# A change to a kernel

A Trainium2 kernel in raw Bass. Each change is traced through the code before it is run; then its result is given, and at the end why.

## The inputs

From the reference program:

~~~python
D_MODEL = 1024
BATCH = 1
SEQ = 512
DEPTH = 2
DEC_BATCH = 8
DEC_SEQ = 1
PAST_LEN = 4096
PAGE_SIZE = 128
N_MIXERS = 2
N_RET_LAYERS = (DEPTH + N_MIXERS - 1) // N_MIXERS
N_GDN_LAYERS = DEPTH // N_MIXERS
RET_HEADS = 4
RET_DK = D_MODEL // RET_HEADS
RET_DV = 2 * RET_DK
RET_IN = 2 * RET_HEADS * RET_DK + 2 * RET_HEADS * RET_DV
RET_CHUNK = 64
ROPE_BASE = 10000.0
GDN_HEADS = 8
GDN_DK = 128
GDN_DV = 128
GDN_QKV = GDN_HEADS * (2 * GDN_DK + GDN_DV)
GDN_IN = GDN_QKV + GDN_HEADS * GDN_DV + 2 * GDN_HEADS
CONV_W = 4
GDN_CHUNK = 64
D_FF = 2816
EPS = 1e-6
kernel_name = 'retention_gdn_macaron_decode_step'
_drawn_inputs = setup_inputs
def setup_inputs(seed: int = 0) -> dict:
    key = jax.random.key(seed)
    ks = jax.random.split(key, 17)
    f32 = jnp.float32
    def nrm(k, shape, scale):
        return jax.random.normal(k, shape, f32) * scale
    x_prompt = nrm(ks[0], (BATCH, SEQ, D_MODEL), 1.0)
    x_sample = nrm(ks[1], (DEC_BATCH, DEC_SEQ, D_MODEL), 1.0)
    state_ret = nrm(ks[2], (N_RET_LAYERS, DEC_BATCH, RET_HEADS, RET_DK, RET_DV), 1.0)
    state_gdn = nrm(ks[3], (N_GDN_LAYERS, DEC_BATCH, GDN_HEADS, GDN_DK, GDN_DV), 0.5)
    state_gdn_conv = nrm(ks[4], (N_GDN_LAYERS, DEC_BATCH, CONV_W - 1, GDN_QKV), 1.0)
    norm_g = 1.0 + nrm(ks[5], (DEPTH, 3, D_MODEL), 0.05)
    ffn_gu = nrm(ks[6], (DEPTH, 2, D_MODEL, 2 * D_FF), D_MODEL ** -0.5)
    ffn_down = nrm(ks[7], (DEPTH, 2, D_FF, D_MODEL), D_FF ** -0.5)
    ret_w_in = nrm(ks[8], (N_RET_LAYERS, D_MODEL, RET_IN), D_MODEL ** -0.5)
    ret_w_out = nrm(ks[9], (N_RET_LAYERS, RET_HEADS * RET_DV, D_MODEL), (RET_HEADS * RET_DV) ** -0.5)
    gdn_w_in = nrm(ks[10], (N_GDN_LAYERS, D_MODEL, GDN_IN), D_MODEL ** -0.5)
    gdn_conv_w = nrm(ks[11], (N_GDN_LAYERS, CONV_W, GDN_QKV), CONV_W ** -0.5)
    gdn_a_log = jnp.log(jax.random.uniform(ks[12], (N_GDN_LAYERS, GDN_HEADS), f32, 1.0, 16.0))
    dt = jnp.exp(jax.random.uniform(ks[13], (N_GDN_LAYERS, GDN_HEADS), f32, math.log(1e-3), math.log(1e-1)))
    gdn_dt_bias = dt + jnp.log(-jnp.expm1(-dt))
    gdn_norm_w = 1.0 + nrm(ks[14], (N_GDN_LAYERS, GDN_DV), 0.05)
    gdn_w_out = nrm(ks[15], (N_GDN_LAYERS, GDN_HEADS * GDN_DV, D_MODEL), (GDN_HEADS * GDN_DV) ** -0.5)
    final_g = 1.0 + nrm(ks[16], (D_MODEL,), 0.05)
    return {'x_prompt': x_prompt, 'x_sample': x_sample, 'state_ret': state_ret, 'state_gdn': state_gdn,
            'state_gdn_conv': state_gdn_conv, 'norm_g': norm_g, 'ffn_gu': ffn_gu, 'ffn_down': ffn_down,
            'ret_w_in': ret_w_in, 'ret_w_out': ret_w_out, 'gdn_w_in': gdn_w_in, 'gdn_conv_w': gdn_conv_w,
            'gdn_a_log': gdn_a_log, 'gdn_dt_bias': gdn_dt_bias, 'gdn_norm_w': gdn_norm_w,
            'gdn_w_out': gdn_w_out, 'final_g': final_g}
def setup_inputs(seed=0):
    import zlib
    import numpy as np
    out = dict(_drawn_inputs(seed))
    spreads = {}
    factors = {'gdn_norm_w': 2.707}
    for name, (base, spread) in spreads.items():
        noise = np.random.default_rng([zlib.crc32(name.encode()), seed]).standard_normal(out[name].shape)
        drawn = base * np.exp(spread * noise) if base else spread * noise
        out[name] = __import__('jax').numpy.asarray(drawn.astype(out[name].dtype))
    for name, factor in factors.items():
        out[name] = (out[name] * factor).astype(out[name].dtype)
    return out
~~~

## The kernel

This version passes the check below. Parts that the changes do not touch are left out, as marked.

~~~python
from contextlib import ExitStack
import concourse.bass as bass
from concourse import mybir
F32 = mybir.dt.float32
F32R = mybir.dt.float32r
ALU = mybir.AluOpType
ACT = mybir.ActivationFunctionType
P = 128
D, SEQ, DEC = 1024, 512, 8
KT = D // P
NTOK = SEQ + DEC
HALF = NTOK // 2
# ... lines 13 to 19 left out
LOW = 32
# ... lines 21 to 26 left out
    def did(self, name):
        assert self.names[self.seen % len(self.names)] == name, (name, self.names[self.seen % len(self.names)])
        self.seen += 1
        return 1
# ... lines 31 to 40 left out
GH, GG, GC, LV = 8, 4, 4, 6
# ... lines 42 to 49 left out
def pairs(before, level, late, samples=None, early={}, norm={}):
    out = []
    for p in range(2):
        both = (2 * p, 2 * p + 1)
        extra = lambda at_: norm.get(at_, "").split() if p else []
        out += extra("start")
        for i, group in enumerate(before):
            for c in both:
                out += [f"{n}.{c}" for n in group.split()]
                out += extra(f"before{i}.{c}")
        for l in range(1, LV + 1):
            for group in level:
                if group == "a" and l == LV:
                    out += extra("last level")
                for c in both:
                    out += [f"{n}{l - (n == 'b')}.{c}" for n in group.split() if not (l == 1 and n == "b")]
                    if group == "a" and l in early and c % 2 == 0:
                        out += [f"os{GC * p + b}" for b in early[l]]
            if samples and l in samples:
                out += [f"{n}{p}" for n in samples[l][0].split()]
                out += [f"{n}{GC * p + b}" for b in samples[l][1] for n in samples[l][2].split()]
            out += extra(f"level{l}")
        for group in late:
            for c in both:
                for n in group.split():
                    out += [f"{n}.{c}"] + extra(f"{n}.{c}")
    return " ".join(out)
# ... lines 77 to 80 left out
PRE_A = Steps("e na beta ebc cd kd ea")
TURN_AFTER = {n: n - 1 for n in range(1, 13)}
LENGTH_AFTER = {n: n - 2 for n in range(2, 10)}
SPREAD_AFTER = {12: [0], 13: [1, 2, 3], 14: [4, 5, 6, 7]}
GDN_T = Steps(" ".join([
    "ct", " ".join((f"cs{TURN_AFTER[n]} " if n in TURN_AFTER else "") + (f"ln{LENGTH_AFTER[n]} " if n in LENGTH_AFTER else "")
                   + " ".join(f"bc{m}" for m in SPREAD_AFTER.get(n, [])) for n in range(16)),
    pairs(["br kt vt kk", "qk mt"], ["b t", "a"], ["u wk", "w o s"],
          early={3: (0,), 5: (2,)}, samples={1: ("r", (), ""), 2: ("", (0, 1), "wr"), 3: ("", (1,), "os"), 4: ("", (2, 3), "wr"), 5: ("", (3,), "os")},
          norm={"before0.2": each(4, "nnA"), "last level": each(4, "nbA"), "w.2": "hu0", "s.2": "hu1", "w.3": "hu2"}),
# ... lines 91 to 101 stand in the diff
    pairs(["eb kb d1 kd vb", "d2", "mt"], ["b t"], ["u wk", "oc"],
          norm={"start": each(4, "sqA"), "before1.3": "sz rtA", "wk.2": "hiA0 hiA1"}),
    each(4, "sqB"), "rtB", each(4, "hiB")]))
GDN_P = Steps(" ".join([
    pairs(["n1"], ["l"], ["s2"], {2: ("", (0, 1), "se"), 4: ("", (2, 3), "se")})]))
class Phase:
    def __init__(self, kind, slots, units, cols, norm, index):
        self.per_slot, self.per_unit = max(slots, units) // slots, max(slots, units) // units
        self.kind, self.slots, self.units, self.cols, self.norm, self.index = kind, slots, units, cols, norm, index
    def slot_done(self, k):
# ... lines 112 to 144 left out
def build(nc, a, outs):
    with ExitStack() as ctx:
# ... lines 147 to 156 left out
        ident = sb("ident", [P, P])
        ones = sb("ones", [P, P])
# ... lines 159 to 162 left out
        sq = sb("sq", [P, 2, NTOK])
        rinv = sb("rinv", [P, NTOK])
        ps = ctx.enter_context(nc.psum_tensor("ps", [P, 8, 512], F32))
# ... lines 166 to 203 left out
        c_stored = sem("c_stored")
# ... lines 205 to 213 left out
        def heads(ap):
            return ap.rearrange("p (h o) -> p h o", o=1).broadcast_to([P, ap.shape[1], P])
        def every(ap):
            return ap.rearrange("p (o n) -> p o n", o=1).broadcast_to([P, GG, P])
        def blocks(ap, l, odd):
            return ap.rearrange("p (m two j) -> p m two j", two=2, j=2 ** l)[:, :, odd, :]
# ... lines 220 to 223 left out
        def spread(n):
            return gpick[:, n:n + 1].broadcast_to([LOW + GH, P])
        def by_two(bank):
            return ps[:, bank, :].rearrange("p (h n) -> p h n", h=2)
        def by_head(bank, n=P):
            return ps[:, bank, 0:GG * n].rearrange("p (h n) -> p h n", h=GG)
# ... lines 230 to 232 left out
        with ExitStack() as st:
# ... lines 234 to 257 left out
            with ExitStack() as scores:
                ktok = sb("ktok", [P, 4, RK], stack=scores)
                pt = sb("pt", [P, 1280], stack=scores)
            yl = sb("yl", [P, 4, NTOK], F32R, stack=st)
        with ExitStack() as st:
# ... lines 263 to 288 left out
            small = sb("small", [P, 7, 5, GH], stack=st)
# ... lines 290 to 306 left out
            with ExitStack() as sc:
                names = "d1 d2 eb kb kd vb m mt t1 la lb u".split()
                chain = [{n: sb(f"{n}_{x_}", [P, GG, P], stack=sc) for n in names} for x_ in range(2)]
                for ch in chain:
                    ch["dd"], ch["wk"] = ch["u"], ch["lb"]
        gsq, roots_o, rst_o = gk, gv[0:GH, 0, :], gyl[0:LOW + GH, 1, :]
        part = {"A": slice(0, 2 * P), "B": slice(2 * P, NTOK)}
        def weighed(b):
            return (sq[:, 0, 0:RV], sq[:, 1, 0:RV], ssq[:, 0:RV], spare[:] if b < RING else osum[:])[b % RING]
        def value_bank(b):
            return b if b < RING else 4 + b % 2
        wt = ssq[:, 0:GG * DEC].rearrange("p (h b) -> p h b", h=GG)
        dg = [sq[:, n, 0:GG * P].rearrange("p (h n) -> p h n", h=GG) for n in range(2)]
        ut, negup, biglo = (gcon[:, n * P:(n + 1) * P] for n in range(3))
# ... lines 321 to 333 left out
        def _(sp):
            sp.dma_start(ident[:], a["c_ident"]).then_inc(consts, 16)
# ... lines 336 to 394 left out
            for t0, t1 in Y_PARTS:
                sp.wait_ge(y_out, 2 * t1)
                for c in range(4):
                    sp.dma_start(outs[0][0, c * P:(c + 1) * P, t0 * P:t1 * P], y_tok[:, c, t0 * P:t1 * P]).then_inc(y_stored, 16)
# ... lines 399 to 401 left out
        def _(pool):
            nc.gpsimd.memset(ones[:], 1.0).then_inc(ones_set, 1)
            nc.gpsimd.memset(eps[:], EPS).then_inc(ones_set, 1)
            def sum_squares(m):
                if m:
                    pool.wait_ge(ssq_sum, m)
                for t in range(KT):
                    pool.wait_ge(x_sq, KT * m + t + 1)
                    if t == 0:
                        nc.gpsimd.tensor_copy(ssq[:], sq[:, t % 2, :]).then_inc(x_ssq, 1)
                    else:
                        pool.wait_ge(x_ssq, KT * m + t)
                        nc.gpsimd.tensor_tensor(ssq[:], ssq[:], sq[:, t % 2, :], ALU.add).then_inc(x_ssq, 1)
# ... lines 415 to 417 left out
            def ret_body(ph, h):
                def state(dram, b):
                    return dram[b, bass.ds(h, 1)].rearrange("h p t e -> p (h t) e")
                first = isinstance(h, int) and h == 0
# ... lines 422 to 436 left out
                for e in range(4):
                    pool.wait_ge(ret_a, RET_A(f"sq{e}", h))
# ... lines 439 to 474 left out
            def gdn_body(ph, g):
                T, V, A, Q = GDN_T, GDN_V, GDN_A, GDN_P
                h0 = g * GG
# ... lines 478 to 487 left out
                pool.wait_ge(gdn_a, A("cse2", g))
                cols = lambda o: o.rearrange("j (y n) -> j y n", y=3)[:, :, h0 * P:(h0 + GG) * P]
                pool.dma_start(cols(outs[4][0, 0]), c_out[0:3]).then_inc(c_stored, 16)
                for b in range(DEC):
                    pool.dma_start(cols(outs[7][0, b]), c_out[4 + 4 * b:7 + 4 * b]).then_inc(c_stored, 16)
                add = lambda o, i0, i1, op: nc.gpsimd.tensor_tensor(o, i0, i1, op)
                for p in range(2):
                    both = [(2 * p + x_, chain[x_]) for x_ in range(2)]
# ... lines 496 to 498 left out
                    for c, ch in both:
                        pool.wait_ge(gdn_v, V(f"dd.{c}", g))
                        if p == 0:
                            pool.wait_ge(c_stored, 144 * (g + 1))
                        add(ch["d1"][:], ch["dd"][:], every(biglo), ALU.add).then_inc(gdn_p, Q.did(f"n1.{c}"))
                    for l in range(1, LV + 1):
                        for c, ch in both:
                            if l < 3:
                                pool.wait_ge(gdn_v, V(f"m0.{c}" if l == 2 else f"L.{c}", g))
                            if l > 2:
                                pool.wait_ge(gdn_t, T(f"t{l - 2}.{c}", g))
                            add(ch["lb" if l % 2 else "la"][:], ch["d1"][:], every(levels[l]), ALU.mult).then_inc(gdn_p, Q.did(f"l{l}.{c}"))
                        if l in (2, 4):
                            for b in range(GC * p + l - 2, GC * p + l):
# ... lines 513 to 515 left out
                                add(mine, mine, heads(eab[:, 0, h0:h0 + GG, b]), ALU.mult).then_inc(gdn_p, Q.did(f"se{b}"))
                    for c, ch in both:
                        pool.wait_ge(gdn_v, V("s0" if c == 0 else f"S.{c - 1}", g))
                        add(gs2[:], gs[:], heads(cdrep[:, c, h0:h0 + GG]), ALU.mult).then_inc(gdn_p, Q.did(f"s2.{c}"))
                    for b in range(GC * p, GC * p + GC):
                        pool.wait_ge(gdn_v, V(f"sn{b}", g))
# ... lines 522 to 528 left out
                pool.wait_ge(gdn_v, V("S.3", g))
                pool.dma_start(outs[3][0, 0, h0:h0 + GG].rearrange("h p e -> p h e"), gs[:]).then_inc(gs_stored, 16)
# ... lines 531 to 556 left out
        def _(pe):
            pe.wait_ge(consts, 48)
            nc.tensor.transpose(ps[:, 7, 0:56], gain_rows[:, :], ident[0:56, 0:56]).then_inc(gains_turned, 1)
            pe.wait_ge(x_landed, 32)
            for t in range(KT):
# ... lines 562 to 568 left out
                nc.tensor.transpose(ps[:, b + 1, 0:DEC], xin_s[:, t * P:(t + 1) * P],
                                    ident[0:DEC, 0:DEC]).then_inc(parts_done, 1)
# ... lines 571 to 589 left out
            def ret_body(ph, h):
                def slot(j):
                    pe.wait_ge(w_low, ph.slot0 + RET_SLOTS * h + j + 1)
                first = isinstance(h, int) and h == 0
                for j in range(4):
                    if first and j == 0:
# ... lines 596 to 602 left out
                if first:
                    pe.wait_ge(ssq_root, ph.norm)
# ... lines 605 to 613 left out
                def turn_k(c, name):
                    for n in range(2):
                        for t in range(2):
                            m_ = nc.tensor.transpose(ps[:, 7, (2 * n + t) * P:(2 * n + t + 1) * P],
                                                     rk[:, t, (c + n) * P:(c + n + 1) * P], ident[:])
                    m_.then_inc(ret_t, RET_T.did(name))
                def turn_v(c):
                    for e in range(4):
                        m_ = nc.tensor.transpose(ps[:, 4 + c, e * P:(e + 1) * P], rv[:, e, c * P:(c + 1) * P], ident[:])
# ... lines 623 to 634 left out
                for e in range(4):
                    m_ = nc.tensor.transpose(ps[0:DEC, 7, e * P:(e + 1) * P], rv[:, e, SEQ:NTOK], ident[:])
                m_.then_inc(ret_t, RET_T.did("vs"))
                pe.wait_ge(ret_a, RET_A("vs", h))
                def value(b):
# ... lines 640 to 645 left out
                    both = pick[:, b:b + 1].broadcast_to([LOW + DEC, P])
                    nc.tensor.matmul(ps[:, value_bank(b), :], both, vst[:], start=True, stop=True)\
                        .then_inc(ret_t, RET_T.did(f"b{b}"))
                for e in range(4):
                    for jb in range(4):
                        m_ = nc.tensor.matmul(ps[:, 4 + e, jb * P:SEQ], vtok[:, jb, e * P:(e + 1) * P],
                                              pt[:, off[jb]:off[jb] + SEQ - P * jb], start=jb == 0, stop=jb == 3)
# ... lines 653 to 656 left out
                for t in range(2):
                    pe.wait_ge(ret_a, RET_A(f"sq{t}", h))
# ... lines 659 to 664 left out
                nc.tensor.matmul(ps[:, 6, :], ones[:], osum[:], start=True, stop=True).then_inc(ret_t, RET_T.did("n"))
                def query(b):
# ... lines 667 to 669 left out
                    for e in range(4):
                        m_ = nc.tensor.matmul(ps[:, 7, e * DEC + b:e * DEC + b + 1], weighed(b)[:, e * P:(e + 1) * P],
                                              ones[:, 0:1], start=True, stop=True)
# ... lines 673 to 675 left out
                for g in range(4):
# ... lines 677 to 703 left out
                    else:
# ... lines 705 to 707 left out
                        for e in range(4):
                            m_ = nc.tensor.matmul(ps[:, 6, 0:DEC], ones[:], osq_s[:, e, :], start=e == 0, stop=e == 3)
# ... lines 710 to 726 left out
            def first_units(ph, paired):
                pe.wait_ge(w_low, ph.slot0 + 1)
                for t in range(KT):
                    if t == 3:
                        norm_sum(ph.norm - 1)
                    pe.wait_ge(x_low, KT * (ph.norm - 1) + t + 1)
# ... lines 733 to 748 left out
            def gdn_pre(ph):
                pe.wait_ge(pre_landed, 112)
                nc.tensor.transpose(ps[:, 4, 0:96], conv_rows[:, :], ident[0:96, 0:96]).then_inc(pre_t, PRE_T.did("cw"))
# ... lines 752 to 757 left out
            def gdn_pre_after(n):
                if n == 2:
                    pe.wait_ge(pre_v, PRE_V("bf", 0))
                    pe.wait_ge(gdn_a, GDN_A("ctc", 0))
                    for c, at_ in enumerate((0, P, 2 * P, 3 * P, NTOK - P)):
                        m_ = nc.tensor.transpose(ps[:, 6, c * 16:(c + 1) * 16], ba_rows[:, at_:at_ + P], ident[0:2 * GH, 0:2 * GH])
                    m_.then_inc(pre_t, PRE_T.did("tb"))
                if n == 5:
                    pe.wait_ge(pre_v, PRE_V("a", 0))
                    a_tok = small[:, 5, 0:4, :].rearrange("p c h -> p (c h)")
                    nc.tensor.matmul(ps[:, 6, 128:160], ut, a_tok, start=True, stop=True).then_inc(pre_t, PRE_T.did("bcol"))
                    nc.tensor.matmul(ps[:, 6, 160:192], ones[:], a_tok, start=True, stop=True).then_inc(pre_t, PRE_T.did("blast"))
                if n == 8:
                    pe.wait_ge(pre_v, PRE_V("smb", 0))
                    nc.tensor.matmul(ps[:, 6, 256:384], ones[:], sm[:].rearrange("p a h b -> p (a h b)"), start=True, stop=True)\
                        .then_inc(pre_t, PRE_T.did("smp"))
            def gdn_body(ph, g):
                T, V, A, Q = GDN_T, GDN_V, GDN_A, GDN_P
                h0 = g * GG
                def v(name):
                    pe.wait_ge(gdn_v, V(name, g))
                def act_(name):
                    pe.wait_ge(gdn_a, A(name, g))
                def did(m_, name):
                    m_.then_inc(gdn_t, T.did(name))
                def turn(n):
                    v(f"ux{n}")
                    if n in (4, 8):
                        act_(f"cse{n // 4 - 1}")
                    did(nc.tensor.transpose(ps[0:TAIL, 7, (n % 4) * P:(n % 4 + 1) * P], uu[:, n % 2, SEQ:U_LEN], ident[:]), f"cs{n}")
                def lengths(n):
                    act_(f"sq{n}")
# ... lines 790 to 792 left out
                    for h in range(2):
                        m_ = nc.tensor.matmul(ps[0:GH, 4 + h, 0:HALF], gather(n), sq[:, n % 2, h * HALF:(h + 1) * HALF],
                                              start=n == 0, stop=n == 7)
                    did(m_, f"ln{n}")
                def spread_out(n):
                    if n == 0:
                        v("rl")
                    if n == 1:
                        act_("cse2")
# ... lines 802 to 807 left out
                if g == 0:
                    pe.wait_ge(ssq_root, ph.norm)
# ... lines 810 to 812 left out
                for n in range(12):
                    m_ = nc.tensor.transpose(ps[:, 6, n * 24:(n + 1) * 24], c_in[:, n // 4, (n % 4) * P:(n % 4 + 1) * P], ident[0:24, 0:24])
# ... lines 815 to 835 left out
                    nc.tensor.matmul(o, hi_w, gyh[:, t, at_], start=t == 0, stop=False)
                    nc.tensor.matmul(o, hi_w, gyl[:, t, at_], start=False, stop=False)
                    return nc.tensor.matmul(o, lo_w, gyh[:, t, at_], start=False, stop=t == GG - 1)
                def first_half(n):
                    if n % 4 == 0:
                        pe.wait_ge(w_low, ph.slot0 + GDN_SLOTS * g + 8 + n // 4 + 1)
                    if n == 0:
                        v("loA1")
                    if n >= 2:
                        v(f"xa{n - 2}")
# ... lines 846 to 851 stand in the diff
                    if l == 1:
                        if step == 0:
                            v("pt.1" if p == 0 else "pt.3")
                        for b in (GC * p + step,) if step < 2 else (GC * p + 2, GC * p + 3):
                            pe.wait_ge(g_landed[b % RING], 32 * g + 16 * p + 16)
                            for h in range(GG):
                                m_ = nc.tensor.matmul(ps[:, 1, h * GC + b % GC:h * GC + b % GC + 1], g_ring[:, b % RING, h, :],
                                                      gk[:, h, SEQ + b:SEQ + b + 1], start=True, stop=True)
                        if step == 2:
# ... lines 861 to 868 stand in the diff
                            for h in range(GG):
                                m_ = nc.tensor.matmul(ps[:, 5 - 4 * (b % 2), h:h + 1], g_ring[:, b % RING, h, :],
                                                      gq[:, h, SEQ + b:SEQ + b + 1], start=True, stop=True)
                            did(m_, f"os{b}")
                for p in range(2):
                    both = [(2 * p + x_, 4 - 4 * x_, chain[x_]) for x_ in range(2)]
                    if p:
                        v("S.1")
                        act_("oc.1")
                    for c, bb, ch in both:
                        at_ = slice(c * P, (c + 1) * P)
# ... lines 880 to 887 stand in the diff
                            did(m_, f"{name}.{c}")
                        if c == 3:
                            v("ssA")
                        for h in range(GG):
                            m_ = nc.tensor.matmul(ps[:, bb + 3, h * P:(h + 1) * P], gk[:, h, at_], gk[:, h, at_], start=True, stop=True)
                        did(m_, f"kk.{c}")
                        if c == 2:
                            for h in range(GG):
                                act_(f"sqA{h}")
                                did(nc.tensor.matmul(ps[0:GH, 3, part["A"]], gather(h), gsq[:, h, part["A"]], start=h == 0, stop=h == GG - 1),
                                    f"nnA{h}")
                    for c, bb, ch in both:
                        at_ = slice(c * P, (c + 1) * P)
                        act_(f"kd.{c}")
# ... lines 902 to 904 left out
                        act_(f"vb.{c}")
                        v(f"m0.{c}")
                        for h in range(GG):
                            m_ = nc.tensor.transpose(ps[:, bb + 2, h * P:(h + 1) * P], ch["m"][:, h, :], ident[:])
                        did(m_, f"mt.{c}")
                    def four(bank, left, right, name):
                        for h in range(GG):
                            m_ = nc.tensor.matmul(ps[:, bank, h * P:(h + 1) * P], left[:, h, :], right[:, h, :], start=True, stop=True)
                        did(m_, name)
                    for l in range(1, LV + 1):
                        for c, bb, ch in both:
                            pe.wait_ge(gdn_p, Q(f"l{l}.{c}", g))
                            if l == 1:
                                act_(f"mt.{c}")
                            else:
                                v(f"a{l - 1}.{c}")
                                for h in range(GG):
                                    m_ = nc.tensor.transpose(ps[:, bb + 2, h * P:(h + 1) * P], ch["mt"][:, h, :], ident[:])
                                did(m_, f"b{l - 1}.{c}")
                                act_(f"t{l - 1}.{c}")
                            four(bb + 3, ch["lb" if l % 2 else "la"], ch["mt"], f"t{l}.{c}")
                        sample_step(p, l, 0)
                        if p and l == LV:
                            v("oz7")
                            v("rlA")
                            for h in range(GG):
                                did(nc.tensor.matmul(ps[:, 5 - 4 * (h // 2), (h % 2) * 2 * P:(h % 2 + 1) * 2 * P], spread(h), rst_o[:, part["A"]],
                                                     start=True, stop=True), f"nbA{h}")
                        for c, bb, ch in both:
                            act_(f"t{l}.{c}")
                            if l == 1:
                                v(f"dd.{c}")
                                act_(f"eb.{c}")
                            else:
                                act_(f"b{l - 1}.{c}")
                            four(bb, ch["m"], ch["t1"], f"a{l}.{c}")
                            sample_step(p, l, 1 + c % 2)
                    for c, bb, ch in both:
                        v(f"a{LV}.{c}")
                        v(f"oz{GC * p + GC - 1}")
                        if p:
                            v(f"yA{c - 2}")
                        four(bb + 1, ch["mt"], ch["vb"], f"u.{c}")
                        act_(f"t{LV}.{c}")
                        four(bb + 3, ch["kb"], ch["mt"], f"wk.{c}")
                    for c, bb, ch in both:
                        act_(f"wk.{c}")
                        v("s0" if c == 0 else f"S.{c - 1}")
                        four(bb, ch["wk"], gs, f"w.{c}")
                        if p:
                            first_half(2 * (c - 2))
                        act_(f"u.{c}")
                        v(f"W.{c}")
                        v(f"qd.{c}")
# ... lines 959 to 963 left out
                        four(bb + 2, ch["kd"], ch["u"], f"s.{c}")
                        if c == 2:
                            act_("wk.3")
# ... lines 967 to 969 left out
                for h in range(GG):
                    act_(f"sqB{h}")
                    if h == 0:
                        v("W.2")
# ... lines 974 to 977 left out
                v("W.3")
                v("S.2")
# ... lines 980 to 994 left out
            for ph in phases:
# ... lines 996 to 1004 left out
                if ph.kind == "gate_up":
                    def body(i, last):
                        for s in range(2):
                            k = ph.slot0 + 2 * i + s
                            pe.wait_ge(w_low, k + 1)
                            if isinstance(i, int) and i == 0 and s == 0:
                                for t in range(KT):
                                    if t == (3 if ph.index else KT - 1):
                                        norm_sum(ph.norm)
                                    pe.wait_ge(x_low, KT * ph.norm + t + 1)
# ... lines 1015 to 1027 left out
                if ph.kind == "down":
                    pe.wait_ge(h_low, FT * (ph.index + 1))
                    def body(i, last):
# ... lines 1031 to 1040 left out
            for t in range(KT):
# ... lines 1042 to 1045 left out
                for c in range(4):
                    nc.tensor.transpose(ps[:, b, c * P:(c + 1) * P], yy[:, t, c * P:(c + 1) * P], ident[:])
                nc.tensor.transpose(ps[0:DEC, b + 1, 0:P], yy[:, t, SEQ:NTOK], ident[:]).then_inc(y_turned, 1)
        @block.scalar
        def _(act):
# ... lines 1051 to 1055 left out
            def scaled(m, t, q, initial=True):
# ... lines 1057 to 1061 left out
                nc.scalar.activation(sq[:, q, :], x[:, t, :], ACT.Square).then_inc(x_sq, 1)
# ... lines 1063 to 1071 left out
            def ret_body(ph, h, last):
                def split_next(j):
                    if not (last and j == RET_SLOTS - 1 and not ph.next_cols):
                        cols = ph.next_cols if last and j == RET_SLOTS - 1 else ph.cols
                        split(ph, ph.slot0 + RET_SLOTS * h + j + 1, (j + 1) % 2, cols,
                              ph.part0 + RET_UNITS * h + RET_SLOT_DONE[j])
                first = isinstance(h, int) and h == 0
                for j in range(4):
                    split_next(j)
                    if first and j == 0:
                        root_of(ph.norm - 1)
# ... lines 1083 to 1093 left out
                if first:
                    act.wait_ge(vst_zero, 1)
                nc.scalar.activation(vst[0:DEC, :], ps[0:DEC, 7, :], ACT.Copy).then_inc(ret_a, RET_A.did("vs"))
                for e in range(4):
# ... lines 1098 to 1101 left out
                    nc.scalar.activation(osq[:, e % 2, :], ps[:, 4 + e, :], ACT.Square).then_inc(ret_a, RET_A.did(f"sq{e}"))
                split_next(4)
                if not first:
# ... lines 1105 to 1126 left out
                for n in range(KT):
                    if n == 3:
                        split_next(7)
                    if last:
                        act.wait_ge(acc_free, ph.unit0 + RET_UNITS * h + 12 + n + 1)
                        scaled(ph.norm, n, n % 2, False)
            def gdn_pre_after(n):
                if n == 2:
                    act.wait_ge(pre_v, PRE_V("m", 0))
                    nc.scalar.activation(small[:, 1], small[:, 1], ACT.Exp).then_inc(pre_a, PRE_A.did("e"))
                    nc.scalar.activation(a_log[:], a_log[:], ACT.Exp).then_inc(pre_a, PRE_A.did("na"))
                    nc.scalar.activation(small[:, 6], ba[:, :, 0:GH], ACT.Sigmoid).then_inc(pre_a, PRE_A.did("beta"))
                if n == 6:
# ... lines 1140 to 1143 left out
                    nc.scalar.activation(small[:, 4, 4, :], small[:, 5, 4, :], ACT.Exp).then_inc(pre_a, PRE_A.did("ea"))
            def gdn_body(ph, g, last):
                T, V, A, Q = GDN_T, GDN_V, GDN_A, GDN_P
                def split_next(j):
                    cols = ph.next_cols if last and j == GDN_SLOTS - 1 else ph.cols
                    split(ph, ph.slot0 + GDN_SLOTS * g + j + 1, (j + 1) % 2, cols, ph.part0 + GDN_UNITS * g + GDN_SLOT_DONE[j])
                def t_(name):
                    act.wait_ge(gdn_t, T(name, g))
                def v(name):
                    act.wait_ge(gdn_v, V(name, g))
                t_("ct")
                nc.scalar.activation(c_old[:], ps[:, 6, 0:12 * 3 * DEC], ACT.Copy).then_inc(gdn_a, A.did("ctc"))
                for n in range(12):
# ... lines 1157 to 1164 left out
                    if n in (4, 8, 11):
                        y_ = min(n // 4 - 1, 2) if n < 11 else 2
                        t_(f"cs{4 * y_ + 3}")
                        if g and y_ == 0:
                            act.wait_ge(c_stored, 144 * g)
                        nc.scalar.activation(c_out[:, y_, :], ps[0:TAIL, 7, :], ACT.Copy).then_inc(gdn_a, A.did(f"cse{y_}"))
                    if n < 8:
                        if n == 0:
                            act.wait_ge(x_ssq, KT * ph.norm)
                        if n >= 2:
                            t_(f"ln{n - 2}")
                        act.wait_ge(gdn_a, A(f"si{n}", g))
                        nc.scalar.activation(sq[:, n % 2, :], dst[:, n % 4, :], ACT.Square).then_inc(gdn_a, A.did(f"sq{n}"))
                    if n == 9:
                        t_("ln7")
# ... lines 1180 to 1184 left out
                def square(h, name):
                    nc.scalar.activation(gsq[:, h, part[name]], gq[:, h, part[name]], ACT.Square).then_inc(gdn_a, A.did(f"sq{name}{h}"))
# ... lines 1187 to 1189 left out
                for p in range(2):
                    both = [(2 * p + x_, 4 - 4 * x_, chain[x_]) for x_ in range(2)]
                    if p:
                        act.wait_ge(gdn_a, A("oc.1", g))
                        t_("vt.1")
                        for h in range(GG):
                            square(h, "A")
                    def copy(dst, bank, name, f_=ACT.Copy):
                        nc.scalar.activation(dst, by_head(bank), f_).then_inc(gdn_a, A.did(name))
                    def by_column(dst, bank, column, name):
                        for h in range(GG):
                            m_ = nc.scalar.activation(dst[:, h, :], by_head(bank)[:, h, :], ACT.Copy, scale=column(g * GG + h))
# ... lines 1202 to 1227 left out
                    for l in range(1, LV + 1):
                        for c, bb, ch in both:
# ... lines 1230 to 1234 left out
                            nc.scalar.activation(blocks(flat(ch["t1"]), l, 1), blocks(ps[:, bb + 3, :], l, 1), ACT.Copy).then_inc(gdn_a, A.did(f"t{l}.{c}"))
# ... lines 1236 to 1264 left out
            for ph in phases:
# ... lines 1266 to 1290 left out
                if ph.kind == "down":
                    def body(i, last):
                        for q in range(2):
# ... lines 1294 to 1301 left out
                            nc.scalar.activation(xh[:, t, :], x[:, t, :], ACT.Copy,
                                                 scale=gains[:, bass.ds(KT * ph.norm + t, 1)]).then_inc(x_high, 1)
                            act.wait_ge(x_ssq, KT * ph.norm + t - 1)
                            act.sem_inc(act_held, 1)
                            nc.scalar.activation(sq[:, q, :], x[:, t, :], ACT.Square).then_inc(x_sq, 1)
# ... lines 1307 to 1313 left out
        def _(dve):
# ... lines 1315 to 1336 left out
            def ret_body(ph, h, last):
# ... lines 1338 to 1345 left out
                first = isinstance(h, int) and h == 0
                V, A, T = RET_V, RET_A, RET_T
                for j, (dst, scale, name) in enumerate(((rq, 1.0, "q"), (rk, RET_SCALE, "k"))):
                    split_next(j)
                    if first and j == 0:
                        dve.wait_ge(ssq_root, ph.norm)
                        nc.vector.reciprocal(rinv[:], rinv[:]).then_inc(ssq_inv, 1)
                        dve.wait_ge(ssq_inv, ph.norm)
# ... lines 1354 to 1377 left out
                nc.vector.tensor_tensor(pt[:, 0:512], ps[:, 4, :], head_c[:, 0:512], ALU.mult).then_inc(ret_v, V.did("pt0"))
                dve.wait_ge(ret_t, T("p1", h))
                nc.vector.tensor_tensor(pt[:, 512:896], ps[:, 5, 0:384], head_c[:, 0:384], ALU.mult).then_inc(ret_v, V.did("pt1"))
                dve.wait_ge(ret_t, T("p23", h))
                nc.vector.tensor_tensor(pt[:, 896:1152], ps[:, 6, 0:256], head_c[:, 0:256], ALU.mult)
                nc.vector.tensor_tensor(pt[:, 1152:1280], ps[:, 6, 256:384], head_c[:, 0:128], ALU.mult).then_inc(ret_v, V.did("pt23"))
# ... lines 1384 to 1429 left out
                for g in range(4):
                    dve.wait_ge(ret_v, V("ro", h))
                    nc.vector.tensor_tensor(ro[:, g, :], ro[:, g, :], rinv_o[:], ALU.mult).then_inc(ret_v, V.did(f"on{g}"))
                    if g == 3:
# ... lines 1434 to 1440 left out
                        nc.vector.tensor_tensor(o_s[:], o_s[:], rinv_s[:].rearrange("p (e b) -> p e b", e=1).broadcast_to([P, 4, DEC]),
# ... lines 1442 to 1461 left out
                for n in range(KT):
# ... lines 1463 to 1467 left out
                    if last:
                        scaled_low(ph.norm, n)
# ... lines 1470 to 1473 left out
            def gdn_pre(ph):
                dve.wait_ge(pre_landed, 112)
                own = gains[:, KT * (ph.norm - 1):KT * ph.norm].rearrange("p (t o) -> p t o", o=1)
                pre_did(nc.vector.tensor_tensor(wba[:], wba[:], own.broadcast_to([P, KT, 2 * GH]), ALU.mult), "wg")
# ... lines 1478 to 1480 left out
                dve.wait_ge(ssq_root, ph.norm)
                nc.vector.reciprocal(rinv[:], rinv[:]).then_inc(ssq_inv, 1)
                dve.wait_ge(ssq_inv, ph.norm)
            def gdn_pre_after(n):
                did, v = pre_did, pre_own
                each_block = lambda t: t[:].rearrange("p (o h) -> p o h", o=1).broadcast_to([P, 5, GH])
                y_, e_, z_, w_, p_, a_ = (small[:, i] for i in range(6))
# ... lines 1488 to 1531 left out
                if n == 7:
                    dve.wait_ge(pre_a, PRE_A("ea", 0))
                    did(nc.vector.tensor_tensor(bebcol[:], ebcol[:], small[:, 6, 0:4, :], ALU.mult), "beb")
                    for i, src, name in ((0, small[:, 4, 4, :], "sma"), (1, small[:, 6, 4, :], "smb")):
                        did(nc.vector.tensor_tensor(sm[:, i], src.rearrange("p (h o) -> p h o", o=1).broadcast_to([P, GH, DEC]),
                                                    smask.rearrange("p (o b) -> p o b", o=1).broadcast_to([P, GH, DEC]), ALU.mult), name)
# ... lines 1538 to 1541 left out
            def gdn_body(ph, g, last):
                T, V, A, Q = GDN_T, GDN_V, GDN_A, GDN_P
                h0 = g * GG
                def split_next(j):
                    cols = ph.next_cols if last and j == GDN_SLOTS - 1 else ph.cols
                    split(ph, ph.slot0 + GDN_SLOTS * g + j + 1, (j + 1) % 2, cols)
                def t_(name):
                    dve.wait_ge(gdn_t, T(name, g))
                def v(name):
                    dve.wait_ge(gdn_v, V(name, g))
                def act_(name):
                    dve.wait_ge(gdn_a, A(name, g))
                def did(m_, name):
                    m_.then_inc(gdn_v, V.did(name))
# ... lines 1556 to 1562 left out
                for n in range(12):
# ... lines 1564 to 1566 left out
                    if n >= 2:
                        t_(f"cs{n - 2}")
# ... lines 1569 to 1574 left out
                    if n == 0:
                        act_("ctc")
# ... lines 1577 to 1579 left out
                    w_ = lambda j: conv_w[:, j, (n // 4) * GH + h0 + n % 4:(n // 4) * GH + h0 + n % 4 + 1]
                    c_ = cv[:, n % 2, :]
                    if n >= 2:
                        act_(f"si{n - 2}")
# ... lines 1584 to 1589 left out
                    if n == 10:
                        act_("rt")
# ... lines 1592 to 1600 left out
                for n in range(3):
# ... lines 1602 to 1604 left out
                    for m in SPREAD_AFTER.get(12 + n, []):
                        t_(f"bc{m}")
# ... lines 1607 to 1609 left out
                def sample_step(p, l):
                    tt = nc.vector.tensor_tensor
                    first = GC * p
                    if l == 1:
                        t_(f"r{p}")
                        w_, at_ = wt[:, :, first:first + GC], slice(first, first + GC)
                        r_ = ps[:, 1, 0:GG * GC].rearrange("p (h b) -> p h b", h=GG)
                        did(tt(w_, r_, eab[:, 0, h0:h0 + GG, at_], ALU.mult), f"wa{p}")
                        v(f"wa{p}")
                        did(tt(w_, gv[:, :, SEQ + first:SEQ + first + GC], w_, ALU.subtract), f"wb{p}")
                        v(f"wb{p}")
                        did(tt(w_, w_, eab[:, 1, h0:h0 + GG, at_], ALU.mult), f"wc{p}")
                        v(f"wc{p}")
# ... lines 1623 to 1628 stand in the diff
                            did(tt(g_ring[:, b % RING], g_ring[:, b % RING], dg[b % 2], ALU.add), f"sn{b}")
                    if l in (3, 5):
# ... lines 1631 to 1641 stand in the diff
                def inverse_split(name):
                    hi_, lo_ = rst_o[0:GH, part[name]], rst_o[LOW:LOW + GH, part[name]]
                    v(f"rn{name}")
                    dve.wait_ge(rst_zero, 3 * g + (2 if name == "A" else 3))
                    did(nc.vector.tensor_copy(hi_, roots_o[:, part[name]]), f"rh{name}")
                    v(f"rh{name}")
                    did(nc.vector.tensor_tensor(lo_, roots_o[:, part[name]], hi_.bitcast(F32), ALU.subtract), f"rl{name}")
                def out_add(n):
                    t_(f"hu{n}")
                    xt = x[:, n, part["A"]]
                    did(nc.vector.tensor_tensor(xt, ps[:, 7 - 4 * (n % 2), 0:2 * P], xt, ALU.add), f"xa{n}")
                v("dq7")
                for p in range(2):
                    both = [(2 * p + x_, 4 - 4 * x_, chain[x_]) for x_ in range(2)]
# ... lines 1656 to 1672 stand in the diff
                        if c == 2:
                            t_("nnA3")
                            did(nc.vector.tensor_copy(roots_o[:, part["A"]], ps[0:GH, 3, part["A"]]), "ssA")
                    for c, bb, ch in both:
                        t_(f"kk.{c}")
                        act_(f"d1.{c}")
                        for h in range(GG):
                            m_ = nc.vector.scalar_tensor_tensor(ch["d1"][:, h, :], by_head(bb + 3)[:, h, :], small[:, 6, c, h0 + h:h0 + h + 1],
                                                                ch["d1"][:, h, :], ALU.mult, ALU.mult)
                        did(m_, f"L.{c}")
                        v(f"L.{c}")
                        did(tt(ch["la"][:], ch["d1"][:], every(levels[0]), ALU.mult), f"l0.{c}")
                        v(f"l0.{c}")
                        did(tt(ch["m"][:], every(ident[:]), ch["la"][:], ALU.subtract), f"m0.{c}")
                    for c, bb, ch in both:
                        t_(f"qk.{c}")
                        act_(f"d2.{c}")
                        did(tt(ch["d2"][:], by_head(bb + 1), ch["d2"][:], ALU.mult), f"pt.{c}")
                        act_(f"eb.{c}")
                        did(tt(ch["eb"][:], gq[:, :, c * P:(c + 1) * P], ch["eb"][:], ALU.mult), f"qd.{c}")
                    if p == 0:
                        split_next(8)
                    for l in range(1, LV + 1):
                        if p and l == LV:
                            for n in range(2):
                                mine = gq[:, 2 * n:2 * n + 2, part["A"]]
                                t_(f"nbA{2 * n + 1}")
                                did(nc.vector.scalar_tensor_tensor(mine, mine, norm_w[:, 0:1], by_two(5 - 4 * n), ALU.mult, ALU.mult), f"yA{n}")
                        for c, bb, ch in both:
                            t_(f"a{l}.{c}")
                            act_(f"mt.{c}" if l == 1 else f"t{l}.{c}")
                            v(f"m0.{c}" if l == 1 else f"a{l - 1}.{c}")
                            mine = blocks(flat(ch["mt"]), l, 1)
                            did(tt(mine, mine, blocks(ps[:, bb, :], l, 1), ALU.subtract), f"a{l}.{c}")
# ... lines 1707 to 1711 left out
                        if p and l == LV:
                            act_("sz")
                            for n in range(2):
                                mine = gq[:, 2 * n:2 * n + 2, part["A"]]
                                v(f"yA{n}")
                                did(tt(mine, mine, gz[:, 2 * n:2 * n + 2, part["A"]], ALU.mult), f"yzA{n}")
                            for n in range(2):
                                both_ = slice(2 * n, 2 * n + 2)
                                act_(f"hiA{n}")
                                t_("nbA3")
                                did(tt(gyl[:, both_, part["A"]], gq[:, both_, part["A"]], gyh[:, both_, part["A"]].bitcast(F32), ALU.subtract), f"loA{n}")
                    for c, bb, ch in both:
                        t_(f"w.{c}")
                        act_(f"u.{c}")
                        did(tt(ch["u"][:], ch["u"][:], by_head(bb), ALU.subtract), f"W.{c}")
                        if c == 3:
                            out_add(1)
                        t_(f"s.{c}")
                        dve.wait_ge(gdn_p, Q(f"s2.{c}", g))
                        did(tt(gs[:], gs2[:], by_head(bb + 2), ALU.add), f"S.{c}")
# ... lines 1732 to 1739 left out
                for h in range(GG):
                    t_(f"nbB{h}")
# ... lines 1742 to 1747 left out
                    for low in ((), (0,), (1,), (2, 3))[h]:
                        act_(f"hiB{low}")
                        if low == 0:
                            t_("nbB3")
                        did(nc.vector.tensor_tensor(gyl[:, low, part["B"]], gq[:, low, part["B"]], gyh[:, low, part["B"]].bitcast(F32), ALU.subtract),
                            f"loB{low}")
                for n in range(KT):
# ... lines 1755 to 1759 left out
                    if last:
                        scaled_low(ph.norm, n)
# ... lines 1762 to 1770 left out
            for ph in phases:
# ... lines 1772 to 1780 left out
                if ph.kind == "gate_up":
                    def body(i, last):
                        for s in range(2):
                            k = ph.slot0 + 2 * i + s
                            cols = ph.next_cols if last and s == 1 else ph.cols
                            split(ph, k + 1, (s + 1) % 2, cols)
                            if isinstance(i, int) and i == 0 and s == 0:
                                dve.wait_ge(ssq_root, ph.norm + 1)
                                nc.vector.reciprocal(rinv[:], rinv[:]).then_inc(ssq_inv, 1)
                                dve.wait_ge(ssq_inv, ph.norm + 1)
# ... lines 1791 to 1795 left out
                            for g, t_ in ((0, gate), (1, up)):
                                dve.wait_ge(parts_done, ph.unit_done(ph.unit0 + 2 * j + g))
                                nc.vector.tensor_tensor(halves(t_[:]), pair(g), halves(rinv[:]), ALU.mult).then_inc(acc_free, 1)
# ... lines 1799 to 1804 left out
                if ph.kind == "down":
                    def body(i, last):
                        for q in range(2):
                            for s in range(2):
                                k = ph.slot0 + 4 * i + 2 * q + s
                                cols = ph.next_cols if last and q == 1 and s == 1 else ph.cols
# ... lines 1811 to 1817 left out
                            scaled_low(ph.norm, t)
# ... lines 1819 to 1883 left out
~~~

## The check

Each version is built for the chip and then run in the instruction-level simulator with its race detector on. The run must end, and the outputs must be finite and agree with the reference within bounds. A version can fail by a data race, a semaphore race, a deadlock, NaN or inf, wrong values, a read of memory that it has not written, or a refusal by the build. The simulator fills memory that was never written with NaN and refuses most reads of bytes that still belong to an earlier tile.

## Change 1, to the kernel above

~~~diff
--- before.py
+++ after.py
@@ -91,11 +91,11 @@
     "hu3 hu4", each(4, "nnB"), "hu5 hu6 hu7", each(4, "nbB")]))
 GDN_V = Steps(" ".join([
     "uz s0", each(11, "ux", "ca", "cb", "cc", "cd"), "ri rh rl ux11 ca11 cb11 cc11 cd11", each(8, "dq"),
-    pairs(["aut", "dd n2", "L l0 m0", "pt qd"], ["a"], ["W S"],
-          {1: ("wa wb wc", (0, 1), "dg"), 2: ("", (0, 1), "kw sn"), 3: ("", (0, 1, 2, 3), "oz"), 4: ("", (2, 3), "kw sn"),
+    pairs(["dd n2", "L l0 m0", "pt qd"], ["a"], ["W S"],
+          {1: ("wa wb wc", (), ""), 2: ("", (0, 1), "kw sn"), 3: ("", (0, 1), "oz"), 4: ("", (2, 3), "kw sn"),
            5: ("", (2, 3), "oz")},
-          norm={"before1.2": "ssA", "level4": "rnA", "level5": "rhA rlA", "last level": "yA0 yA1", "level6": "yzA0 yzA1 loA0 loA1",
-                "S.2": "xa0", "W.3": "xa1", "S.3": "xa2"}).replace("oz2 oz3", "dg2 dg3", 1).replace("oz6 oz7", "dg6 dg7", 1),
+          norm={"before0.2": "ssA", "level4": "rnA", "level5": "rhA rlA", "last level": "yA0 yA1", "level6": "yzA0 yzA1 loA0 loA1",
+                "S.2": "xa0", "W.3": "xa1", "S.3": "xa2"}),
     "xa3 xa4 rnB rhB rlB xa5 xa6 yB0 yzB0 yB1 yzB1 xa7 loB0 yB2 yzB2 loB1 yB3 yzB3 loB2 loB3"]))
 GDN_A = Steps(" ".join([
     "ctc", each(4, "si", "sq"), "si4 cse0 sq4 si5 sq5 si6 sq6 si7 sq7 si8 cse1 si9 rt si10 si11 cse2",
@@ -846,6 +846,10 @@
                     for t in range(GG):
                         m_ = out_part(n, "A", t)
                     did(m_, f"hu{n}")
+                def rows_of(bank, column, right, name):
+                    for h in range(GG):
+                        m_ = nc.tensor.matmul(ps[:, bank, h * P:(h + 1) * P], column(h).broadcast_to([P, P]), right, start=True, stop=True)
+                    did(m_, name)
                 v("dq7")
                 act_("si11")
                 def sample_step(p, l, step):
@@ -861,8 +865,8 @@
                             did(m_, f"r{p}")
                     if l in (2, 4) and step == 2:
                         for b in range(GC * p + l - 2, GC * p + l):
-                            v(f"dg{b}")
-                            did(nc.tensor.matmul(ps[:, 5 - 4 * (b % 2), :], ones[:], sq[:, b % 2, 0:GG * P], start=True, stop=True), f"wr{b}")
+                            v(f"wc{p}" if l == 2 else f"oz{b - 2}")
+                            rows_of(5 - 4 * (b % 2), lambda h: wt[:, h, b:b + 1], ident[:], f"wr{b}")
                     if l in (3, 5) and step:
                         for b in (GC * p + l - 4 + step,):
                             v(f"sn{b}")
@@ -880,8 +884,7 @@
                         if p == 0 and c == 1:
                             unit(15)
                             pe.wait_ge(acc_free, ph.unit0 + GDN_UNITS * g + 16)
-                        v(f"aut.{c}")
-                        did(nc.tensor.matmul(ps[:, bb, :], ones[:], ch["t1"][:].rearrange("p h n -> p (h n)"), start=True, stop=True), f"br.{c}")
+                        rows_of(bb, lambda h: small[:, 5, c, h0 + h:h0 + h + 1], ut, f"br.{c}")
                         for n, src, name in ((1, gk, "kt"), (2, gv, "vt")):
                             for h in range(GG):
                                 m_ = nc.tensor.transpose(ps[:, bb + n, h * P:(h + 1) * P], src[:, h, at_], ident[:])
@@ -1623,6 +1626,8 @@
                     if l in (2, 4):
                         for b in range(first + l - 2, first + l):
                             t_(f"wr{b}")
+                            if l == 4:
+                                v(f"sn{b - 2}")
                             did(tt(dg[b % 2], by_head(5 - 4 * (b % 2)), heads(gk[:, :, SEQ + b]), ALU.mult), f"kw{b}")
                             dve.wait_ge(gdn_p, Q(f"se{b}", g))
                             v(f"kw{b}")
@@ -1631,11 +1636,6 @@
                         for b in range(first + l - 3, first + l - 1):
                             t_(f"os{b}")
                             did(nc.vector.tensor_copy(gq[:, :, SEQ + b], ps[:, 5 - 4 * (b % 2), 0:GG]), f"oz{b}")
-                    if l in (1, 3):
-                        if l == 3:
-                            v(f"sn{first + 1}")
-                        for b in range(first + l - 1, first + l + 1):
-                            did(tt(dg[b % 2], every(ident[:]), heads(wt[:, :, b]), ALU.mult), f"dg{b}")
                 def inverse(name):
                     act_(f"rt{name}")
                     did(nc.vector.reciprocal(roots_o[:, part[name]], roots_o[:, part[name]]), f"rn{name}")
@@ -1656,17 +1656,12 @@
                     tt = nc.vector.tensor_tensor
                     hs = lambda t, c: heads(t[:, c, h0:h0 + GG])
                     for c, bb, ch in both:
-                        if p:
-                            t_(f"s.{c - 2}")
-                            v(f"S.{c - 2}")
-                        else:
-                            dve.wait_ge(c_stored, 144 * (g + 1))
-                            act_("cse2")
-                        did(tt(ch["t1"][:], every(ut), heads(small[:, 5, c, h0:h0 + GG]), ALU.mult), f"aut.{c}")
-                    for c, bb, ch in both:
                         if p == 0 and c == 1:
                             gate_unit(3)
                         t_(f"br.{c}")
+                        if c == 0:
+                            dve.wait_ge(c_stored, 144 * (g + 1))
+                            act_("cse2")
                         did(tt(ch["dd"][:], by_head(bb), hs(bcol, c), ALU.subtract), f"dd.{c}")
                         v(f"dd.{c}")
                         did(tt(ch["d2"][:], ch["dd"][:], every(negup), ALU.add), f"n2.{c}")
~~~

### Trace

1. Hunks in the diff's order.
 - `GDN_V`: drops `aut.*` and `dg*`. `dd n2` becomes group 0, `ssA` moves to `before0.2`, level 3 names `oz` for samples 0 and 1, and the `.replace` calls go.
 - PE helper `rows_of`: four fp32 matmuls into one bank, with a `[P,1]` column broadcast to `[P,P]` as stationary operand.
 - PE `wr{b}`: reads `wt` (in `ssq`) and `ident` instead of `ones` and `sq`. Banks 5 and 1; waits `wc{p}` or `oz{b-2}`.
 - PE `br.{c}`: reads `small[:,5,c,...]` and `ut` instead of `ch["t1"]`. Bank `bb`; loses its `aut` wait.
 - DVE `kw{b}`: gains `v(sn{b-2})` at level 4.
 - DVE `dg{b}` block removed, with its `v(sn{first+1})`.
 - DVE `aut` loop removed, with waits `s.{c-2}`, `S.{c-2}`, `c_stored` and `cse2`. The last two move to just before `dd.0` and `dd.2`.

2. Algebra. The old `br` was ones.T @ (ut[p,n]·a[p,h]), the sum over p of a[p,h]·ut[p,n]. The new one has stationary a[p,h] in every column and moving `ut`, which gives the same sum, replicated on all 128 output rows. The old `wr` was ones.T @ (ident[p,n]·wt[p,h,b]) = wt[n,h,b]. The new one gives the same value. Output index h occupies columns h·128 to h·128+127, as `by_head` reads them. Values agree.

3. Legality. `wt[:, h, b:b+1]` and `small[:, 5, c, h0+h:h0+h+1]` are `[P,1]` slices with partitions in dim 0 and a zero step after it. The output is 128 columns in one 2 KiB bank. The moving operands `ut` and `ident[:]` are `[P,P]`. A broadcast stationary of the same form stands in `pick[:, b:b+1].broadcast_to([LOW + DEC, P])`. Each of the four matmuls has `start=True`. The Trainium skill's PSUM page says such a start clears bits over the whole bank but not data; none of the four accumulates later, so columns 0..127 survive the start for h=1. Closed.

4. Who writes the new PE operands? `a` in `small[:,5]` is awaited by PE with `PRE_V("a", 0)`, after which PE reads `small[:, 5, 0:4, :]` and `ut` in `bcol`. Chunks c=0..3 lie inside 0:4. `wt` columns 0..3 are finished by `wc0`, columns 4..7 by `wc1`. At l=2, PE waits `wc{p}`; at l=4 it waits `oz{b-2}`, a later count on the same semaphore. Closed.

5. Can `wt` be overwritten while PE reads it? In p=1, `wa1` writes columns 4..7 only. In g=1, `wa0` comes after DVE has met `t_("wr0")`..`t_("wr7")` of g=0. Closed by `t_(f"wr{b}")`.

6. Banks of `wr`. For p=0, l=2: wr0 goes to bank 5, where qk.0 was read by pt.0, before wc0. wr1 goes to bank 1, where r0 was read by wa0, also before wc0. For l=4: wr2 goes to bank 5, last holding os0, and `v("oz0")` covers its read. wr3 goes to bank 1 with `oz1`. For p=1, l=2: wr4 and wr5 wait wc1, after oz2, oz3 and wa1. For l=4: wr6 and wr7 wait oz4 and oz5. No bank is taken early.

7. The scratch `dg` in `sq`. kw0 first overwrites `sq` after `t_("wr0")`; PE issued wr0 after ln7, the last reader of ACT's squares. At l=4, kw2 overwrites slot 0, read by sn0, and `v("sn0")` is added; kw3 has `v("sn1")`. At p=1, l=2, kw4 overwrites slot 0 read by sn2. `t_("wr4")` implies PE saw wc1, which DVE completes after sn2. The removed `v(sn{first+1})` is therefore replaced. Closed.

8. Step names. Level 1 is now `wa wb wc` with an empty sample tuple; level 3 is oz0 oz1 (oz4 oz5), level 5 is oz2 oz3 (oz6 oz7). The DVE branches make exactly these. In the merged loop c=2 gives dd.2, n2.2, ssA, then dd.3, n2.3, matching `before0.2`. No counter mismatch.

9. Deadlock around unit 15? PE issues br.0, kt.0, vt.0 and kk.0, then `unit(15)`, then waits `acc_free`. DVE takes br.0, makes dd.0 and n2.0, then `gate_unit(3)`. The printed c=0 matmuls need nothing from DVE after n2.0. For l=4, oz0 and oz1 come from os0 and os1 at l=3. No cycle. ssA waits nnA3, issued at c=2, before PE's `v("ssA")` at c=3.

10. The removed `aut` waits, p=1. dd.2 writes `ch["u"]`, read by s.0 on PE. PE waits `v("S.1")` and `act_("oc.1")` before br.2, and DVE waits br.2. s.0, S.0 and W.0 are all ordered before dd.2. Bank 4 was read by W.0 and bank 0 by W.1, both before S.1.

11. The removed `aut` waits, p=0. Bank 7 gets kk.0 after cs11 was copied out by cse2; PE's `spread_out(1)` already waits `cse2`. Banks used by the spreads are covered by PE's `v("dq7")`.

12. Is `c_out` still being stored when chain memory is written? DVE's first chain write, dd.0, follows `wait_ge(c_stored, 144*(g+1))`; 9 DMAs × 16 = 144. Pool's d1 write has its own wait and follows dd. ACT's `eb.0` and `kb.0`: formerly br.0 implied `c_stored`, and now it does not. Whether those tiles share bytes with `c_out`, and whether ACT has its own wait, stands in omitted lines (290 to 306, 1202 to 1227). The printed lines establish no conflict, so this stays open as a risk of a data race.

13. Weighing. Algebra, banks, scratch slots, counters and operand legality all close. The riskiest new access that can be checked is kw2 over sn0's operand, closed by `v(f"sn{b - 2}")`. The one remaining doubt is ACT's first chain writes against the `c_out` stores, which would show as a data race if unguarded. The forecast is that the version passes.

Verdict before the run: it passes the check (chance of passing: 62 in 100).

### Result

The version read memory that it had not written, or went out of bounds.

~~~text
RuntimeError: Attempt to read data for sbuf tensor t1_0 (id: 95) accessed memory that's potentially conflicting with
  - c_in (line 148, 
~~~

## Trying a fix

The message, cut after `c_in (line 148, `, says that a read of `t1_0` met bytes still owned by `c_in`. Change 1 removed `aut.{c}`, which alone wrote all of `ch["t1"]`. ACT's `t1.0` copy fills only `blocks(..., 1, 1)`, columns 2 and 3 of every 4, yet PE's `a1.0` streams all 512 columns through `four(bb, ch["m"], ch["t1"], ...)`. The unwritten columns feed only output columns that DVE ignores, but they are still read. A repair has to write every column before `a1`. Bank `bb + 3` is written whole by `four`, so ACT can copy it whole at level 1, with no new step; `t1_1` is mended alike. Step 12 left another loss of `aut`: `br.0` no longer implies `c_stored`, and the printed lines do not show whether ACT's `eb.0` and `kb.0` are guarded otherwise. ACT gets its own wait.

~~~diff
--- before.py
+++ after.py
@@ -1193,4 +1193,6 @@
                 for p in range(2):
                     both = [(2 * p + x_, 4 - 4 * x_, chain[x_]) for x_ in range(2)]
+                    if p == 0:
+                        act.wait_ge(c_stored, 144 * (g + 1))
                     if p:
                         act.wait_ge(gdn_a, A("oc.1", g))
@@ -1236,5 +1238,6 @@
                                     .then_inc(gdn_a, A.did(f"b{l - 1}.{c}"))
                             t_(f"t{l}.{c}")
-                            nc.scalar.activation(blocks(flat(ch["t1"]), l, 1), blocks(ps[:, bb + 3, :], l, 1), ACT.Copy).then_inc(gdn_a, A.did(f"t{l}.{c}"))
+                            used = lambda ap: blocks(ap, l, 1) if l > 1 else ap
+                            nc.scalar.activation(used(flat(ch["t1"])), used(ps[:, bb + 3, :]), ACT.Copy).then_inc(gdn_a, A.did(f"t{l}.{c}"))
                     for c, bb, ch in both:
                         t_(f"u.{c}")
~~~

The level 1 copy now covers all 512 columns of `t1` in each pair and each `g`, and later levels replace only their own blocks, so no column of `c_in` is read. Step names and counts stay. ACT's new wait for 144 * (g + 1) follows its own `cse2`, which releases Pool's nine stores, so a deadlock is unlikely. The remaining risk is a left-out access whose order rested on `aut` or `dg`, or a different shape from `flat`. A pass is likely. Chance of passing: 80 in 100.

The patched version passed the check.

The run confirms that the patched version passes; it was not run on a chip. The full level 1 copy cures the refused read by copying 256 more columns per chunk. It was not the only possible repair, as "has to write every column" says: each `a{l}` could instead read only the columns that ACT writes at its level, since DVE uses no others. The new `c_stored` wait puts ACT's chain work behind the stores, an order that `br.0` implied before change 1. That hunk rests on a guess at left-out lines and was not run alone, so neither its need nor its cure is proven.

## Why change 1 failed

By the check's text, most reads of bytes that still belong to an earlier tile are refused, and this one was, though its result is not used. Before the change `aut.0` and `aut.1` wrote both `t1` tiles whole, and PE waited on them before `br`. By the Trainium skill's TensorE page a matmul is `lhsT.T @ rhs`, so a stale moving column spoils only its own output column, and DVE takes only `blocks(ps[:, bb, :], l, 1)`. In the printed code a chip would not be harmed by this read, and the columns that the patch adds to the copy change no value that is used.

The trace in hindsight. Steps 10 and 11 treated the removed `aut` loop as a set of waits. Neither asked who else read `ch["t1"]`, the tile that loop wrote; step 4 checked only the new operands' writers. The unstated assumption was that `br` was its sole consumer. Step 13 was therefore false where it called the `c_out` stores the one remaining doubt and forecast a pass. Step 1 was also false where it put the moved waits before `dd.2` as well: they stand under `if c == 0`, and the second pair has only c = 2 and 3, so they run before `dd.0` alone. That slip did not cause the failure, since the old waits too were taken only in the first pair.

Printed code showed otherwise: `four(bb, ch["m"], ch["t1"], f"a{l}.{c}")` takes the full tile, and the definition `[:, :, odd, :]` with `j=2 ** l` shows that ACT's copy leaves half of it out.

Step 12's doubt, ACT's chain writes against the `c_out` stores, is not decided by the patched version's pass. The patched version adds a wait there, so its pass does not tell whether the change alone had a race.

To carry over. When a change removes a full write of a reused scratch tile, list every later reader of that tile and compare its columns with those the remaining writers cover, starting at the first loop level.
